# A change to a kernel

A Trainium2 kernel in raw Bass. Each change is traced through the code before it is run; then its result is given, and at the end why.

## The inputs

From the reference program:

~~~python
D_MODEL = 1024
BATCH = 1
SEQ = 256
DEPTH = 2
GRID_W = 64
NA_HEADS = 8
NA_HEAD_DIM = 64
NA_WIDTH = NA_HEADS * NA_HEAD_DIM
NA_WIN_R = 8
NA_WIN_C = 16
DA_HEADS = 4
DA_HEAD_DIM = 64
DA_V_DIM = 2 * DA_HEAD_DIM
DA_WIDTH = DA_HEADS * DA_V_DIM
MIX_WIDTH = NA_WIDTH + DA_WIDTH
IN_COLS = 4 * NA_WIDTH + 4 * DA_WIDTH
Q_BLOCK = 128
T5_BUCKETS = 32
T5_MAX_EXACT = 8
T5_MAX_DIST = 128
NORM_EPS = 1e-6
SUBLN_EPS = 1e-5
N_MEM = 256
N_MIXERS = 3
HEAD_DIM = 64
MIX_HEADS = 12
MIX_WIDTH_2 = MIX_HEADS * HEAD_DIM
XA_HEADS = 4
XA_WIDTH = XA_HEADS * HEAD_DIM
OUT_IN = MIX_WIDTH_2 + XA_WIDTH
ROPE_THETA = 500000.0
ROT_DIM = HEAD_DIM // 4
LN_EPS = 1e-5
RMS_EPS = 1e-6
DEEPNORM_ALPHA = (2.0 * DEPTH) ** 0.25
DEEPNORM_BETA = (8.0 * DEPTH) ** -0.25
NSA_KV_HEADS = 4
NSA_GROUP = MIX_HEADS // NSA_KV_HEADS
NSA_KV_WIDTH = NSA_KV_HEADS * HEAD_DIM
CMP_LEN = 32
CMP_STRIDE = 16
CMP_HIDDEN = 128
SEL_BLOCK = 64
SEL_TOPK = 16
WINDOW = 512
NSA_QBLOCK = 32
MLA_Q_RANK = 256
MLA_V = 64
def setup_inputs(seed=0):
    out = dict(first_inputs(seed))
    for name, value in second_inputs(seed + 1).items():
        if name != "x":
            out[name + "_2"] = value
    return out
def setup_inputs(seed=0):
    import zlib
    import numpy as np
    out = dict(_drawn_inputs(seed))
    spreads = {}
    factors = {'norm_g': 3.612,
     'na_rpb': 4.175,
     'subln_g': 8.0,
     'final_g': 4.54,
     'nsa_cmp_pe_2': 5.167,
     'mla_q_norm_2': 8.0,
     'mla_kv_norm_2': 8.0,
     'moe_b_grp_2': 7.693,
     'moe_b_exp_2': 6.194}
    for name, (base, spread) in spreads.items():
        noise = np.random.default_rng([zlib.crc32(name.encode()), seed]).standard_normal(out[name].shape)
        drawn = base * np.exp(spread * noise) if base else spread * noise
        out[name] = __import__('jax').numpy.asarray(drawn.astype(out[name].dtype))
    for name, factor in factors.items():
        out[name] = (out[name] * factor).astype(out[name].dtype)
    return out
~~~

## The kernel

This version passes the check below. Parts that the changes do not touch are left out, as marked.

~~~python
import math
from contextlib import ExitStack
import concourse.bass as bass
import numpy as np
from concourse import mybir
F32 = mybir.dt.float32
I32 = mybir.dt.int32
ALU = mybir.AluOpType
ACT = mybir.ActivationFunctionType
AX = mybir.AxisListType
P = 128
S = 256
D = 1024
NC = D // P
NEG = -1.0e30
LOW = -3.0e38
DEPTH = 2
ALPHA = (2.0 * DEPTH) ** 0.25
# ... lines 19 to 24 stand in the diff
    def __init__(self, sem):
        self.sem = sem
        self.n = 0
        self.todo = []
        self.known = {}
    def wait(self, *toks):
        for tok in toks:
            for sem, value in tok:
                if self.known.get(id(sem), 0) < value:
                    self.known[id(sem)] = value
                    self.todo.append(lambda e, sem=sem, value=value: e.wait_ge(sem, value))
# ... lines 36 to 49 stand in the diff
class Buf:
    def __init__(self, mem):
        self.ap = mem[tuple(slice(None) for _ in mem.shape)]
        self.free = []
class Ring:
    def __init__(self, bufs):
        self.bufs = bufs
        self.i = 0
    def get(self):
        b = self.bufs[self.i % len(self.bufs)]
        self.i += 1
        return b
def build_program(nc, T, out):
    with ExitStack() as ctx:
        def sb(name, shape, dt=F32):
            return ctx.enter_context(nc.sbuf_tensor(name, shape, dt))
        def sem(name):
            return ctx.enter_context(nc.semaphore(name))
        pe, dve, act, pool, sp = (Queue(sem("s_" + n)) for n in ("pe", "dve", "act", "pool", "sp"))
        banks = [Buf(ctx.enter_context(nc.psum_tensor(f"ps{i}", [P, 512], F32))) for i in range(8)]
        ringA, ringT, ringO = Ring(banks[0:4]), Ring(banks[4:6]), Ring(banks[6:8])
        x = sb("x", [P, 2, D])
# ... lines 72 to 80 stand in the diff
        mv = sb("mv", [P, 2, 2, S])
        gb = sb("gb", [P, 2, D])
        small = sb("small", [P, 1024])
        st = sb("st", [P, 1536])
        ident = sb("ident", [P, P])
        caus = sb("caus", [P, S])
        ringSb = Ring([Buf(sb(f"sb{i}", [P, 2, S])) for i in range(3)])
        ringE = Ring([Buf(sb(f"e{i}", [P, 2, S])) for i in range(4)])
        ringP = Ring([Buf(sb(f"p{i}", [P, 2, S])) for i in range(2)])
        slots = [sb(f"w{i}", [P, 4096]) for i in range(NSLOT)]
        slot_sem = [sem(f"s_w{i}") for i in range(NSLOT)]
        cols = [0]
        def stat(n):
            cols[0] += n
            assert cols[0] <= 1536
            return st[:, cols[0] - n:cols[0]]
        scol = [0]
# ... lines 98 to 102 left out
        def load(pairs, *toks, q=None):
            s = sem(f"s_l{nload[0]}")
            nload[0] += 1
            for dst, src in pairs:
                (q or act).dma(dst, src, s, *toks)
            return [(s, 16 * len(pairs))]
        units = []
        def w_unit(src, c0, n):
            chunks = src.shape[0] // P
            def f(slot):
                return [(slot[:, 0:chunks * n].rearrange("p (c n) -> p c n", n=n),
                         src.rearrange("(c p) n -> p c n", p=P)[:, :, c0:c0 + n])]
            units.append(f)
        def kv_unit(slot):
            v = slot[:, :].rearrange("p (c k j d) -> p c k j d", c=NC, k=4, j=2)
            return [(v[:, c, :, j, :], T["nsa_w_in_2"][0, P * c:P * c + P, 768 + 256 * j:1024 + 256 * j].rearrange("p (k d) -> p k d", k=4))
                    for j in range(2) for c in range(NC)]
        def cmp_unit(slot):
            return [(slot[64 * j:64 * j + 64, :].rearrange("p (l n) -> p l n", l=32),
                     T["nsa_cmp_w1_2"][0, j].rearrange("(l d) n -> d l n", d=64)) for j in range(2)]
        def uq_unit(slot):
            return [(slot[:, 0:2304].rearrange("p (c n) -> p c n", c=2),
                     T["mla_w_uq_2"][0].rearrange("(c p) n -> p c n", p=P)),
                    (slot[:, 2304:3840], T["mla_w_ukv_2"][0])]
        for l in range(DEPTH):
            for u in range(8):
                w_unit(T["w_in"][l], 512 * u, 512)
            for u in range(2):
                w_unit(T["w_out"][l], 512 * u, 512)
        for l in range(DEPTH):
            w_unit(T["mem_w_kv_2"][l], 0, 512)
        for l in range(DEPTH):
            if l == 0:
                for c0, n in ((0, 384), (384, 384), (768, 512), (1280, 512), (1792, 512), (2304, 292)):
                    if c0 == 768:
                        units.append(kv_unit)
                    else:
                        w_unit(T["nsa_w_in_2"][0], c0, n)
                units.append(cmp_unit)
            else:
                w_unit(T["mla_w_in_2"][0], 0, 416)
                w_unit(T["mla_w_in_2"][0], 416, 256)
# ... lines 145 to 154 stand in the diff
        def fetch(u, toks):
            if u < len(units):
                k = u % NSLOT
                for dst, src in units[u](slots[k]):
                    sp.dma(dst, src, slot_sem[k], toks)
                    landed[k] += 16
                ready[u] = [(slot_sem[k], landed[k])]
        def weights(n=None, chunks=NC):
            u = taken[0]
            taken[0] += 1
            w = slots[u % NSLOT]
            if n:
                w = w[:, 0:chunks * n].rearrange("p (c n) -> p c n", n=n)
            return u, w, ready[u]
        def done(u, toks):
            fetch(u + NSLOT, toks)
        def group(pairs, out_ap, *toks):
            pe.wait(*toks)
            for i, (l, r) in enumerate(pairs):
                fn = I(nc.tensor.matmul, out_ap, l, r, start=(i == 0), stop=(i == len(pairs) - 1))
                if i == len(pairs) - 1:
                    return pe.run(fn)
                pe.quiet(fn)
        def flip(out_ap, in_ap):
            k = in_ap.shape[0]
            return I(nc.tensor.transpose, out_ap, in_ap, ident[0:k, 0:k])
        turn = [0]
        def evac(out_ap, in_ap, *toks, scale=None, eng=None):
            turn[0] += 1
            if eng is None:
                eng = act if turn[0] % 2 else dve
            if eng is act:
                return act.run(I(nc.scalar.activation, out_ap, in_ap, ACT.Copy, scale=1.0 if scale is None else scale), *toks)
            if scale is None:
                return dve.run(I(nc.vector.tensor_copy, out_ap, in_ap), *toks)
            return dve.run(I(nc.vector.tensor_scalar, out_ap, in_ap, scale, None, ALU.mult), *toks)
        def flip_all(src, dst, nch, *toks, gain=None):
            got = []
            for c2 in range(0, nch, 2):
                n = min(2, nch - c2)
                b = ringT.get()
                pe.wait(b.free, *toks)
                for i in range(n):
                    for t in range(2):
                        fn = flip(b.ap[:, (i * 2 + t) * P:(i * 2 + t + 1) * P], src[:, t, (c2 + i) * P:(c2 + i + 1) * P])
                        if i == n - 1 and t == 1:
                            tok = pe.run(fn)
                        else:
                            pe.quiet(fn)
                if gain is None:
                    b.free = evac(dst[:, c2:c2 + n, :], b.ap[:, 0:n * S].rearrange("p (c s) -> p c s", c=n), tok)
# ... lines 206 to 209 left out
                got = got + b.free
# ... lines 211 to 255 left out
        oneh.free = t1
        scr = nc.dram_tensor("t5_scratch", (P, 2048), F32, kind="Internal").ap()
        t_y = load([(scr, u5)], t_u5)
# ... lines 259 to 280 left out
        def attention(jobs):
            def scores(j):
                j["E"], j["sum"], j["tE"] = [], [], []
                for q, k in j["parts"]:
                    b = ringA.get()
                    bs = b.ap.rearrange("p (t k) -> p t k", t=2)
                    pe.wait(b.free, *j["toks"])
                    for t in range(2):
                        n = P if j["causal"] and t == 0 else S
                        fn = I(nc.tensor.matmul, bs[:, t, 0:n], q(t), k[:, 0:n], start=True, stop=True)
                        tok = pe.run(fn) if t else pe.quiet(fn)
                    mx, nm, sm = stat2("mx"), stat2("nm"), stat2("sm")
                    if j["bias"]:
                        z = ringSb.get()
                        src = z.ap
# ... lines 296 to 301 left out
                    else:
                        z = b
                        src = bs
# ... lines 305 to 307 left out
                    E = ringE.get()
# ... lines 309 to 318 left out
            def turned(j):
                E = j["E"][0]
# ... lines 321 to 344 left out
                pe.wait(b.free, tE)
                todo = [(0, 0), (0, 1), (1, 1)] if j["causal"] else [(0, 0), (0, 1), (1, 0), (1, 1)]
                for i, (kc, t) in enumerate(todo):
                    fn = flip(b.ap[:, (kc * 2 + t) * P:(kc * 2 + t + 1) * P], E.ap[:, t, kc * P:(kc + 1) * P])
                    tok = pe.run(fn) if i == len(todo) - 1 else pe.quiet(fn)
                E.free = tok
                PT = ringP.get()
# ... lines 352 to 359 left out
            def values(j):
                b = ringO.get()
                PT, dv = j["PT"], j["dv"]
                pe.wait(b.free, j["tPT"])
# ... lines 364 to 381 left out
        def cols_T(w, c0, n, rhs, dst, scale, tw, *toks):
            got = []
            for c2 in range(0, n // P, 2):
# ... lines 385 to 390 left out
                got = got + b.free
# ... lines 392 to 405 left out
        def project_out(t_y, add):
            t_T = flip_all(y, hT.ap, NC, t_y, hT.free)
            for half in range(2):
                u, w, tw = weights(512)
# ... lines 410 to 417 left out
        for l in range(DEPTH):
# ... lines 419 to 429 left out
            t_h = flip_all(xn.ap, hT.ap, NC, t1, hT.free, t_const, gain=ng[:, 8 * l:8 * l + 8])
            xn.free = t_h
            t_pr = []
            for a in range(2):
                for i in range(2):
                    u, w, tw = weights(512)
# ... lines 436 to 438 left out
                for i in range(2):
                    u, w, tw = weights(512)
                    if i == 0:
                        got = []
                        act.wait(t_vv)
                        dve.wait(t_vv)
                        tok = rows(w, 0, 512, hT.ap, tw, copy_rows(lambda t: vv[:, t, 512 * a:512 * a + 512], got), t_h)
                        t_pr = t_pr + got
                    else:
# ... lines 448 to 451 left out
                        t_gate = []
# ... lines 453 to 456 left out
            for t in range(2):
                gv = sg[:, t, 512:1024].rearrange("p (h d) -> p h d", h=4)
                t_G = pool.run(I(nc.gpsimd.tensor_tensor,
                    gv, gv, sub[:, 128 * l:128 * l + 128].unsqueeze(1).broadcast_to([P, 4, 128]), ALU.mult), t_gate, t_sub)
            jobs = []
            t_out = []
# ... lines 463 to 504 left out
            def add(t, half, ps, tok):
# ... lines 506 to 512 left out
            t_y = hT.free
        rstd, tok = row_rstd(lambda t: x[:, t, :], D, 1e-6, t_x)
        t_g = load([(gb[:, 0, :], T["final_g"].partition_broadcast(P))], t_out)
# ... lines 516 to 519 left out
        xn.free = tok
# ... lines 521 to 524 left out
        for l in range(DEPTH):
            u, w, tw = weights(512)
            g, _ = cols_T(w, 0, 256, memT, mkT[:, l], None, tw, t_mT)
            got = []
# ... lines 529 to 534 left out
        t1 = load([(pos_i[:, :], T["posT"])])
        t1 = dve.run(I(nc.vector.tensor_copy, posf, pos_i[:, :]), t1)
# ... lines 537 to 548 left out
        for part in range(3):
            c = float(np.float32(rest)) if part == 2 else float(np.floor(rest * 2.0 ** (7 + 11 * part)) / 2.0 ** (7 + 11 * part))
            rest -= c
            t2 = dve.run(I(nc.vector.scalar_tensor_tensor, out=ang, in0=kf, scalar=-c, in1=ang, op0=ALU.mult, op1=ALU.add), t2)
        t2 = dve.run(I(nc.vector.tensor_scalar, ang[:, :, 1, :], ang[:, :, 1, :], math.pi / 2, None, ALU.add), t2)
        t2 = dve.run(I(nc.vector.tensor_scalar, ang, ang, 3.1415925, -3.1415925, ALU.min, ALU.max), t2)
        t_trig = act.run(I(nc.scalar.activation, trig, ang, ACT.Sin), t2)
        def rope(view, heads, half, f0, tmp, tsl, np_, *toks):
            nt = view.shape[1]
            sn = trig[0:np_, tsl, 0, f0:f0 + half].unsqueeze(2).broadcast_to([np_, nt, heads, half])
            cs = trig[0:np_, tsl, 1, f0:f0 + half].unsqueeze(2).broadcast_to([np_, nt, heads, half])
            a, b = view[:, :, :, 0:half], view[:, :, :, half:2 * half]
            n = nt * heads * half
            tm = [tmp[0:np_, i * n:(i + 1) * n].rearrange("p (t h d) -> p t h d", t=nt, h=heads) for i in range(4)]
            for t in range(nt):
                for o, i0, i1 in ((0, a, cs), (1, b, sn), (2, a, sn), (3, b, cs)):
                    tok = dve.run(I(nc.vector.tensor_tensor, tm[o][:, t], i0[:, t], i1[:, t], ALU.mult), t_trig, *toks)
            for t in range(nt):
                dve.run(I(nc.vector.tensor_tensor, a[:, t], tm[0][:, t], tm[1][:, t], ALU.subtract), tok)
                tok2 = dve.run(I(nc.vector.tensor_tensor, b[:, t], tm[2][:, t], tm[3][:, t], ALU.add), tok)
            return tok2
        def layer_norm(i, j, t_z, z):
            t_gl = load([(gb[:, 0, :], T["ln_g_2"][i, j].partition_broadcast(P)),
                         (gb[:, 1, :], T["ln_b_2"][i, j].partition_broadcast(P))], gb_free_box[0])
            mv2, rstd = stat(4), stat(2)
            for t in range(2):
                bs = stat(12)
                for h in range(2):
                    tok = dve.run(I(nc.vector.bn_stats, bs[:, 6 * h:6 * h + 6], z[:, t, 512 * h:512 * h + 512]), t_z)
                tok = dve.run(I(nc.vector.bn_aggr, mv2[:, 2 * t:2 * t + 2], bs), tok)
            tok = rsqrt(rstd, mv2[:, 1:4:2], 1.0, 1e-5, tok)
            got = []
            for t in range(2):
                tk = dve.run(I(nc.vector.tensor_scalar, z[:, t, :], z[:, t, :], mv2[:, 2 * t:2 * t + 1], rstd[:, t:t + 1],
                                                           ALU.subtract, ALU.mult), tok)
                tk = dve.run(I(nc.vector.tensor_tensor, z[:, t, :], z[:, t, :], gb[:, 0, :], ALU.mult), tk, t_gl)
                got = got + dve.run(I(nc.vector.tensor_tensor, x[:, t, :], z[:, t, :], gb[:, 1, :], ALU.add), tk)
            gb_free_box[0] = got
            return got
        gb_free_box = [gb_free]
        def cross_jobs(l, q_of, t_q, t_ok, t_out):
            jobs = []
            for h in range(4):
                def finish(ps, r, tok, h=h):
                    for t in range(2):
                        c = slice(768 + 64 * h, 832 + 64 * h)
                        tk = dve.run(I(nc.vector.tensor_scalar, y[:, t, c], ps[:, t, :], r.ap[:, t:t + 1], None, ALU.mult), tok, t_ok)
                    r.free = tk
                    t_out.extend(tk)
                    return tk
                o, c = 64 * (h % 2), h // 2
                jobs.append(dict(parts=[(lambda t, o=o, c=c: q_of[o:o + 64, c, t * P:(t + 1) * P], mkT[o:o + 64, l, c, :])],
                                 bias=None, causal=False, scale=1.0, lam=None, v=lambda kc, h=h: mv[:, l, kc, 64 * h:64 * h + 64],
                                 dv=64, toks=[t_q, t_mem], finish=finish))
            return jobs
# ... lines 604 to 620 stand in the diff
                a = W[:, used[0]:used[0] + n]
                used[0] += n
                if len(dims) == 2:
                    return a.rearrange("p (a b) -> p a b", a=dims[0])
                if len(dims) == 3:
                    return a.rearrange("p (a b c) -> p a b c", a=dims[0], b=dims[1])
                return a
            chain = [tok + t_rw + t_const]
            def v(fn):
                chain[0] = dve.run(fn, chain[0])
            lg = tmp(2, 20)
            v(I(nc.vector.tensor_tensor, lg, b.ap[:, 0:40].rearrange("p (t n) -> p t n", t=2),
                                        rb.unsqueeze(1).broadcast_to([P, 2, 20]), ALU.add))
            b.free = chain[0]
            one_to_four = tmp(4)
            for i in range(4):
                v(I(nc.vector.memset, one_to_four[:, i:i + 1], float(4 - i)))
            o4 = one_to_four.unsqueeze(1).broadcast_to([P, 2, 4])
            def softmax4(src):
                m, ee, s, r, p = tmp(2), tmp(2, 4), tmp(2), tmp(2), tmp(2, 4)
                v(I(nc.vector.tensor_reduce, m, src, AX.X, ALU.max))
                v(I(nc.vector.tensor_tensor, ee, src, m.unsqueeze(2).broadcast_to([P, 2, 4]), ALU.subtract))
                chain[0] = act.run(I(nc.scalar.activation, ee, ee, ACT.Exp), chain[0])
                v(I(nc.vector.tensor_reduce, s, ee, AX.X, ALU.add))
                v(I(nc.vector.reciprocal, r, s))
                v(I(nc.vector.tensor_tensor, p, ee, r.unsqueeze(2).broadcast_to([P, 2, 4]), ALU.mult))
                return p
            def first_max(p):
                m, q, k, o = tmp(2), tmp(2, 4), tmp(2), tmp(2, 4)
                v(I(nc.vector.tensor_reduce, m, p, AX.X, ALU.max))
                v(I(nc.vector.tensor_tensor, q, p, m.unsqueeze(2).broadcast_to([P, 2, 4]), ALU.is_equal))
                v(I(nc.vector.tensor_tensor, q, q, o4, ALU.mult))
                v(I(nc.vector.tensor_reduce, k, q, AX.X, ALU.max))
                v(I(nc.vector.tensor_tensor, o, o4, k.unsqueeze(2).broadcast_to([P, 2, 4]), ALU.is_equal))
                return m, o
            pg = softmax4(lg[:, :, 0:4])
            gp, og = first_max(pg)
            sel, le = tmp(2, 16), tmp(2, 4)
            for t in range(2):
                v(I(nc.vector.tensor_tensor, sel[:, t].rearrange("p (g e) -> p g e", g=4),
                                                 lg[:, t, 4:20].rearrange("p (g e) -> p g e", g=4),
                                                 og[:, t].unsqueeze(2).broadcast_to([P, 4, 4]), ALU.mult))
            v(I(nc.vector.tensor_reduce, le, sel.rearrange("p t (g e) -> p t e g", g=4), AX.X, ALU.add))
            pe4 = softmax4(le)
            m1, o1 = first_max(pe4)
            pm = tmp(2, 4)
            v(I(nc.vector.scalar_tensor_tensor, out=pm, in0=o1, scalar=-4.0, in1=pe4, op0=ALU.mult, op1=ALU.add))
            m2, o2 = first_max(pm)
            s12 = tmp(2)
            v(I(nc.vector.tensor_tensor, s12, m1, m2, ALU.add))
            v(I(nc.vector.reciprocal, s12, s12))
            g1, g2 = tmp(2), tmp(2)
            for m, g, o in ((m1, g1, o1), (m2, g2, o2)):
                v(I(nc.vector.tensor_tensor, g, m, s12, ALU.mult))
# ... lines 675 to 753 stand in the diff
            def add(t, half, ps, tok):
                c = slice(512 * half, 512 * half + 512)
                tk = dve.run(I(nc.vector.scalar_tensor_tensor, out=xn.ap[:, t, c], in0=x[:, t, c], scalar=ALPHA, in1=ps,
                                                              op0=ALU.mult, op1=ALU.add), tok, xn.free)
                t_z.extend(tk)
                return tk
            project_out(t_out, add)
            return layer_norm(l, 0, t_z, xn.ap)
        t_T = flip_all(x, hT.ap, NC, t_x, hT.free)
        QN = nat[:, 0:2560].rearrange("p (t n) -> p t n", t=2)
        t_n = []
        act.wait(t_nat)
        dve.wait(t_nat)
        for G in range(2):
            u, w, tw = weights(384)
            def use(t, ps, tok, G=G):
                dst = QN[:, t, 384 * G:384 * G + 384].rearrange("p (i g d) -> p g i d", i=3, g=2)
                tk = evac(dst, ps.rearrange("p (g i d) -> p g i d", g=2, i=3), tok, scale=0.125)
                t_n.extend(tk)
                return tk
            tok = rows(w, 0, 384, hT.ap, tw, use, t_T)
            done(u, tok)
        u, w, tw = weights(512)
        kc = qk[:, 10:16, :].rearrange("p a b -> p (a b)")[:, 0:5 * 272].rearrange("p (h s) -> p h s", h=5)
        t_kc = pool.run(I(nc.gpsimd.memset, kc, 0.0), t_out)
        t_pe = load([(kc[64 * j:64 * j + 64, 4, 0:32], T["cmp_peT"][j]) for j in range(2)], t_kc)
        for h2 in range(2):
            b = ringA.get()
            for i in range(2):
                h = 2 * h2 + i
                tok = group([(w[:, c, P * h:P * h + P], hT.ap[:, c, :]) for c in range(NC)],
                            b.ap[:, i * S:(i + 1) * S], b.free, tw, t_T)
            b.free = evac(kc[:, 2 * h2:2 * h2 + 2, 0:S], b.ap.rearrange("p (h s) -> p h s", h=2), tok, t_kc)
            t_pe = t_pe + b.free
        done(u, tok)
        for k in range(2):
            u, w, tw = weights(512)
            def use(t, ps, tok, k=k):
                tk = evac(QN[:, t, 768 + 256 * k:1024 + 256 * k], ps[:, 0:256], tok, eng=act)
                t_n.extend(tk)
                tk = evac(vv[:, t, 256 * k:256 * k + 256], ps[:, 256:512], tok, tk, eng=act)
                t_n.extend(tk)
                return tk
            tok = rows(w, 0, 512, hT.ap, tw, use, t_T)
            done(u, tok)
        u, w, tw = weights(292)
# ... lines 800 to 804 left out
        tok = rows(w, 0, 36, hT.ap, tw, use, t_T)
        xqT = v5[:, :, :].rearrange("p h m -> p (h m)")[:, 0:512].rearrange("p (c s) -> p c s", c=2)
        t_xq, tok = cols_T(w, 36, 256, hT.ap, xqT, 0.125, tw, t_T, t_out)
        done(u, tok)
        hT.free = tok
        t1 = rope(QN.rearrange("p t (h d) -> p t h d", d=64), 20, 8, 0, xn.ap.rearrange("p a b -> p (a b)"), slice(0, 2), P, t_n, xn.free)
        t_qT = flip_all(QN, qk[:, 0:10, :], 10, t1, t_out)
        xn.free = t_qT
        u, w1, tw = weights()
# ... lines 814 to 833 left out
        b.free = t1 = evac(kcn[0:15, :], b.ap[0:15, 0:256], tok, t_trig, eng=act)
        t1 = rope(kcn[0:15, :].rearrange("p (t h d) -> p t h d", t=1, h=4), 4, 8, 0, sg[:, 1, 512:1024], slice(2, 3), 15, t1)
# ... lines 836 to 839 left out
        b.free = t_kcT = evac(kcT[:, :, 0:15], b.ap[:, 0:32].rearrange("p (c n) -> p c n", c=2)[:, :, 0:15], tok, eng=act)
# ... lines 841 to 854 left out
        b1.free = b2.free = t_v
        def slot_of(h):
            G, r = h // 6, h % 6
# ... lines 858 to 865 left out
        toks = []
        for g2 in range(2):
# ... lines 868 to 910 left out
        xn.free = t_EC + tok2
# ... lines 912 to 934 left out
        t_nat_box[0] = t_qT
        t_x = residual(0, t_out2)
        t_x = moe(0, t_x)
        t_T = flip_all(x, hT.ap, NC, t_x, hT.free)
        cn = sg[:, 0, 160:160 + 832].rearrange("p (t n) -> p t n", t=2)
        t_n = []
        act.wait(t_out2)
        dve.wait(t_out2)
        u, w, tw = weights(416)
        got = []
        tok = rows(w, 0, 416, hT.ap, tw, copy_rows(lambda t: cn[:, t, :], got), t_T, t_trig)
        done(u, tok)
        u, w, tw = weights(256)
        t_xq, tok = cols_T(w, 0, 256, hT.ap, xqT, 0.125, tw, t_T, t_out2)
        done(u, tok)
        hT.free = tok
# ... lines 951 to 960 left out
        t1 = pool.run(I(nc.gpsimd.memset, kr[:, :, 0:64], 0.0), xn.free)
        t1 = t1 + act.run(I(nc.scalar.activation, kr[:, :, 64:96], cn[:, :, 384:416], ACT.Copy), got, xn.free)
        t1 = rope(kr[:, :, 64:96].rearrange("p t (h d) -> p t h d", h=1), 1, 16, 8, xn.ap[:, 0, 128:1024], slice(0, 2), P, t1)
# ... lines 964 to 967 left out
        b.free = t_kr = evac(krT[64:96, :], b.ap[64:96, 0:S], tok, eng=act)
        u, w, tw = weights()
# ... lines 970 to 994 left out
        t1 = rope(QM.rearrange("p t (h d) -> p t h d", d=96)[:, :, :, 64:96], 12, 16, 8, gb.rearrange("p a b -> p (a b)"), slice(0, 2), P, t_qn, gb_free_box[0])
# ... lines 996 to 1004 left out
        xn.free = t_k
        jobs = []
        t_out3 = []
        for h in range(12):
            def finish(ps, r, tok, h=h):
                for t in range(2):
                    c = slice(64 * h, 64 * h + 64)
                    tk = dve.run(I(nc.vector.tensor_scalar, y[:, t, c], ps[:, t, :], r.ap[:, t:t + 1], None, ALU.mult), tok, t_y)
# ... lines 1013 to 1015 left out
            jobs.append(dict(parts=[(lambda t, h=h: qk[0:96, h, t * P:(t + 1) * P], KT(h, 0, 96))], bias=cbias, causal=True,
                             scale=1.0 / math.sqrt(96.0), lam=None, v=lambda kc, h=h: vv[:, kc, 64 * h:64 * h + 64], dv=64,
                             toks=[t_q, t_k], finish=finish))
        jobs += cross_jobs(1, xqT, t_xq, t_y, t_out3)
        attention(jobs)
        hT.free = t_out3
        t_nat_box[0] = t_q
        t_x = residual(1, t_out3)
        t_x = moe(1, t_x)
        s_out = sem("s_out")
        sp.dma(out[0].rearrange("(t p) d -> p t d", p=P), x[:, :, :], s_out, t_x)
        sp.wait([(s_out, 16)])
        block = ctx.enter_context(nc.Block())
        @block.sync
        def _(e):
            sp.emit(e)
        @block.tensor
        def _(e):
            pe.emit(e)
        @block.vector
        def _(e):
            dve.emit(e)
        @block.scalar
        def _(e):
            act.emit(e)
        @block.gpsimd
        def _(e):
            pool.emit(e)
_INS = ["x", "norm_g", "w_in", "lambda_q1", "lambda_k1", "lambda_q2", "lambda_k2", "subln_g", "t5_table", "w_out",
        "final_g", "mem_2", "positions_2", "nsa_w_in_2", "nsa_cmp_pe_2", "nsa_cmp_w1_2", "nsa_cmp_w2_2", "mla_w_in_2",
        "mla_q_norm_2", "mla_w_uq_2", "mla_kv_norm_2", "mla_w_ukv_2", "mem_w_kv_2", "w_out_2", "ln_g_2", "ln_b_2",
        "moe_w_grp_2", "moe_b_grp_2", "moe_w_exp_2", "moe_b_exp_2", "moe_w_gate_2", "moe_w_up_2", "moe_w_down_2"]
def shape_constants():
    c = {}
    c["c_ident"] = np.eye(P, dtype=np.float32)
    q, k = np.arange(P)[:, None], np.arange(P)[None, :]
    c["c_caus"] = np.concatenate([np.zeros((P, P)), np.where(k <= q, 0.0, NEG)], 1).astype(np.float32)
    col = np.arange(64)
    lo = np.clip(col - 8, 0, 48)[:, None]
    ok = (col[None, :] >= lo) & (col[None, :] < lo + 16)
    c["c_na"] = np.tile(np.where(ok, 0.0, NEG), (2, 1)).astype(np.float32)
    end = np.arange(16) * 16 + 31
    tok = (np.arange(2)[None, :] * P + np.arange(P)[:, None])[:, :, None]
    ok = end[None, None, :] <= tok
    c["c_cmadd"] = np.where(ok, 0.0, NEG).astype(np.float32).reshape(P, 32)
# ... lines 1061 to 1066 stand in the diff
    bucket = np.where(a < 8, a, 7 + sum((a >= b).astype(np.int64) for b in (8, 12, 16, 23, 32, 46, 64, 91)))
    bucket = bucket + np.where(rel > 0, 16, 0)
    c["c_onehot"] = (np.arange(32)[:, None] == bucket[None, :]).astype(np.float32)
    return c
def kernel(**inputs):
    import numpy as _np
    import concourse.bacc as _bacc
    from concourse import mybir as _mybir
    from concourse.bass_utils import run_bass_kernel_spmd as _run
    nc = _bacc.Bacc("TRN2", target_bir_lowering=False, num_devices=1)
    data = {n: _np.ascontiguousarray(inputs[n]) for n in _INS}
    rpb = _np.asarray(inputs["na_rpb"])[:, :, 4:11, :]
    data["rpb_pad"] = _np.pad(rpb, ((0, 0), (0, 0), (0, 0), (48, 49)))
    data["norm_gT"] = _np.ascontiguousarray(data.pop("norm_g").reshape(2, NC, P).transpose(2, 0, 1).reshape(P, 2 * NC))
    data["cmp_peT"] = _np.ascontiguousarray(data.pop("nsa_cmp_pe_2")[0].transpose(0, 2, 1))
    data["mla_gT"] = _np.ascontiguousarray(_np.concatenate(
        [data.pop("mla_q_norm_2")[0], data.pop("mla_kv_norm_2")[0]]).reshape(3, P).T)
    pos = data.pop("positions_2")[0]
    ends = _np.pad(pos[31::16], (0, P - 15))
    data["posT"] = _np.ascontiguousarray(_np.stack([pos[0:P], pos[P:S], ends], 1))
    data.update(shape_constants())
    arrays, args = {}, {}
    for n, a in data.items():
        arrays[f"in_{n}"] = a
        args[n] = nc.dram_tensor(f"in_{n}", a.shape, _mybir.dt.from_np(a.dtype), kind="ExternalInput").ap()
    out = nc.dram_tensor("out_0", (1, S, D), F32, kind="ExternalOutput").ap()
# ... lines 1093 to 1095 left out
~~~

## The check

Each version is built for the chip and then run in the instruction-level simulator with its race detector on. The run must end, and the outputs must be finite and agree with the reference within bounds. A version can fail by a data race, a semaphore race, a deadlock, NaN or inf, wrong values, a read of memory that it has not written, or a refusal by the build. The simulator fills memory that was never written with NaN and refuses most reads of bytes that still belong to an earlier tile.

## Change 1, to the kernel above

~~~diff
--- before.py
+++ after.py
@@ -19,6 +19,8 @@
 NSLOT = 5
 MASK_COLS = 64
 E_N = 16
+CAP = 96
+NBLK = -(-S // CAP)
 def I(fn, *args, **kw):
     return lambda: fn(*args, **kw)
 class Queue:
@@ -36,14 +38,40 @@
     def run(self, fn, *toks):
         self.wait(*toks)
         self.n += 1
-        self.todo.append(lambda e: fn().then_inc(self.sem, 1))
-        return [(self.sem, self.n)]
+        sem = self.sem
+        self.todo.append(lambda e: fn().then_inc(sem, 1))
+        return [(sem, self.n)]
     def quiet(self, fn, *toks):
         self.wait(*toks)
         self.todo.append(lambda e: fn())
     def dma(self, dst, src, sem, *toks):
         self.wait(*toks)
         self.todo.append(lambda e: e.dma_start(dst, src).then_inc(sem, 16))
+    def flag(self, ap, most, *toks):
+        box = []
+        self.wait(*toks)
+        self.todo.append(lambda e: box.append(e.value_load(ap, min_val=0, max_val=most)))
+        self.box = box
+    def begin(self, sem):
+        self.outer = (self.todo, self.sem, self.n, dict(self.known))
+        self.todo, self.sem, self.n = [], sem, 0
+    def end(self, limit):
+        if self.n:
+            self.wait([(self.sem, self.n)])
+        body = self.todo
+        self.todo, self.sem, self.n, self.known = self.outer
+        box = self.box
+        def branch(e):
+            with e.If(box[0] > limit):
+                for fn in body:
+                    fn(e)
+        self.todo.append(branch)
+        if self.n:
+            self.wait([(self.sem, self.n)])
+        self.n += 1
+        sem = self.sem
+        self.todo.append(lambda e: e.sem_inc(sem, 1))
+        return [(sem, self.n)]
     def emit(self, eng):
         for fn in self.todo:
             fn(eng)
@@ -72,9 +100,9 @@
         hT = Buf(sb("hT", [P, NC, S]))
         xn = Buf(sb("xn", [P, 2, D]))
         qk = sb("qk", [P, 16, S])
-        vv = sb("vv", [P, 2, D])
+        vy = sb("vy", [P, 4, D])
+        vv, y = vy[:, 0:2, :], vy[:, 2:4, :]
         sg = sb("sg", [P, 2, D])
-        y = sb("y", [P, 2, D])
         nat = sb("nat", [P, 3072])
         v5 = sb("v5", [P, 4, 384])
         mkT = sb("mkT", [P, 2, 2, S])
@@ -145,10 +173,12 @@
                 units.append(uq_unit)
             for u in range(2):
                 w_unit(T["w_out_2"][l], 512 * u, 512)
-            for e in range(E_N):
-                w_unit(T["moe_w_gate_2"][l, e], 0, 512)
-                w_unit(T["moe_w_up_2"][l, e], 0, 512)
-                w_unit(T["moe_w_down_2"][l, e], 0, 1024)
+            for e in range(E_N + 1):
+                if e < E_N:
+                    w_unit(T["moe_w_gate_2"][l, e], 0, 512)
+                    w_unit(T["moe_w_up_2"][l, e], 0, 512)
+                if e:
+                    w_unit(T["moe_w_down_2"][l, e - 1], 0, 1024)
         landed = [0] * NSLOT
         ready = {}
         taken = [0]
@@ -604,17 +634,21 @@
         def cbias(t):
             return caus[:, P:S] if t == 0 else caus[:, :]
         def moe(l, t_x):
-            rw = nat[:, 0:160].rearrange("p (c n) -> p c n", n=20)
-            rb = nat[:, 160:180]
+            tail = v5[:, :, :].rearrange("p h m -> p (h m)")[:, 512:1536]
+            rw = tail[:, 0:160].rearrange("p (c n) -> p c n", n=20)
+            rb = tail[:, 160:180]
+            below, ones, iota = tail[:, 192:320], tail[:, 320:448], tail[:, 448:448 + CAP]
             t_rw = load([(rw[:, :, 0:4], T["moe_w_grp_2"][l].rearrange("(c p) n -> p c n", p=P)),
                          (rw[:, :, 4:20], T["moe_w_exp_2"][l].rearrange("(c p) n -> p c n", p=P)),
                          (rb[:, 0:4], T["moe_b_grp_2"][l].partition_broadcast(P)),
-                         (rb[:, 4:20], T["moe_b_exp_2"][l].partition_broadcast(P))], t_nat_box[0])
+                         (rb[:, 4:20], T["moe_b_exp_2"][l].partition_broadcast(P)),
+                         (below, T["c_below"]), (ones, T["c_ones"]), (iota, T["c_iota"])], t_tail[0])
             t_T = flip_all(x, hT.ap, NC, t_x, hT.free)
             b = ringT.get()
             for t in range(2):
                 tok = group([(hT.ap[:, c, t * P:(t + 1) * P], rw[:, c, :]) for c in range(NC)], b.ap[:, 20 * t:20 * t + 20], b.free, t_rw, t_T)
-            W = nat[:, 192:1024]
+            t_logit = tok
+            W = tail[:, 576:1024]
             used = [0]
             def tmp(*dims):
                 n = int(np.prod(dims))
@@ -675,79 +709,171 @@
                 v(I(nc.vector.tensor_tensor, g, g, gp, ALU.mult))
                 v(I(nc.vector.tensor_tensor, o, o, g.unsqueeze(2).broadcast_to([P, 2, 4]), ALU.mult))
             v(I(nc.vector.tensor_tensor, o1, o1, o2, ALU.add))
-            gate = tmp(2, 16)
-            for t in range(2):
-                v(I(nc.vector.tensor_tensor, gate[:, t].rearrange("p (g e) -> p g e", g=4),
-                                                 og[:, t].unsqueeze(2).broadcast_to([P, 4, 4]),
-                                                 o1[:, t].unsqueeze(1).broadcast_to([P, 4, 4]), ALU.mult))
-            t_gate = chain[0]
-            bg, bu = banks[4], banks[5]
-            tb = Ring([banks[6], banks[7]])
-            acc = banks[0:4]
-            steps = [(e, t) for e in range(E_N) for t in range(2)]
-            ww = {}
-            state = {}
-            def up(i):
-                e, t = steps[i]
-                if t == 0:
-                    ww[e] = [weights(512), weights(512), weights(1024, 4)]
-                (ug, wg, tg), (uu, wu, tu), _ = ww[e]
-                tok_g = group([(hT.ap[:, c, t * P:(t + 1) * P], wg[:, c, :]) for c in range(NC)], bg.ap, bg.free, tg, t_T)
-                hs = ringSb.get()
-                hsf = hs.ap[:, :, :].rearrange("p a b -> p (a b)")
-                bg.free = t_s = act.run(I(nc.scalar.activation, hsf, bg.ap, ACT.Silu), tok_g, hs.free)
-                tok_u = group([(hT.ap[:, c, t * P:(t + 1) * P], wu[:, c, :]) for c in range(NC)], bu.ap, bu.free, tu)
-                hh = ringE.get()
-                hhf = hh.ap[:, :, :].rearrange("p a b -> p (a b)")
-                bu.free = hs.free = t_h = dve.run(I(nc.vector.scalar_tensor_tensor,
-                    out=hhf, in0=hsf, scalar=gate[:, t, e:e + 1], in1=bu.ap, op0=ALU.mult, op1=ALU.mult), tok_u, t_s, t_gate, hh.free)
-                if t == 1:
-                    done(ug, tok_g)
-                    done(uu, tok_u)
-                    hT.free = tok_u
-                state[i] = (hh, hhf, t_h)
-            def down(i):
-                e, t = steps[i]
-                hh, hhf, t_h = state[i]
-                b = tb.get()
-                pe.wait(b.free, t_h)
-                for f in range(4):
-                    fn = flip(b.ap[:, f * P:(f + 1) * P], hhf[:, f * P:(f + 1) * P])
-                    tok = pe.run(fn) if f == 3 else pe.quiet(fn)
-                hh.free = tok
-                PT = ringP.get()
-                pT = PT.ap[:, :, :].rearrange("p a b -> p (a b)")
-                b.free = t_p = evac(pT, b.ap, tok, PT.free)
-                ud, wd, td = ww[e][2]
-                pe.wait(t_p, td)
-                for half in range(2):
-                    a = acc[2 * t + half]
-                    if e == 0:
-                        pe.wait(a.free)
-                    for f in range(4):
-                        fn = I(nc.tensor.matmul,
-                            a.ap, pT[:, f * P:(f + 1) * P], wd[:, f, 512 * half:512 * half + 512],
-                            start=(e == 0 and f == 0), stop=(e == E_N - 1 and f == 3))
-                        tok = pe.run(fn) if (f == 3 and half == 1) else pe.quiet(fn)
-                PT.free = tok
-                if t == 1:
-                    done(ud, tok)
-                return tok
-            for i in range(len(steps) + 1):
-                if i < len(steps):
-                    up(i)
-                if i >= 1:
-                    tok = down(i - 1)
-            t_z = []
-            for t in range(2):
-                for half in range(2):
-                    a = acc[2 * t + half]
-                    c = slice(512 * half, 512 * half + 512)
-                    a.free = dve.run(I(nc.vector.scalar_tensor_tensor,
-                        out=xn.ap[:, t, c], in0=x[:, t, c], scalar=ALPHA, in1=a.ap, op0=ALU.mult, op1=ALU.add), tok, xn.free)
-                    t_z = a.free
-            t_nat_box[0] = t_gate + tok
-            return layer_norm(l, 1, t_z, xn.ap)
+            b = ringT.get()
+            pe.wait(b.free, chain[0])
+            pe.quiet(I(nc.tensor.matmul, b.ap[:, 0:4], below, og[:, 0], start=True, stop=True))
+            tok = group([(ones, og[:, 0]), (below, og[:, 1])], b.ap[:, 4:8])
+            tok = group([(ones, og[:, 0]), (ones, og[:, 1])], b.ap[:, 8:12])
+            rank, place, most = tmp(2, 4), tmp(2), tmp(1)
+            chain[0] = chain[0] + tok
+            v(I(nc.vector.tensor_tensor, rank, b.ap[:, 0:8].rearrange("p (t g) -> p t g", t=2), og, ALU.mult))
+            v(I(nc.vector.tensor_reduce, place, rank, AX.X, ALU.add))
+            v(I(nc.vector.tensor_reduce, most, b.ap[:, 8:12], AX.X, ALU.max))
+            b.free = chain[0]
+            v(I(nc.vector.tensor_copy, count_i[:, :], most))
+            t_route = chain[0]
+            qf = qk[:, :, :].rearrange("p a b -> p (a b)")
+            GS = 4 * CAP
+            Sel = qf[:, 0:2 * GS].rearrange("p (t n) -> p t n", t=2)
+            SelT = qf[0:CAP, 2 * GS:2 * GS + 1024].rearrange("p (g s) -> p g s", g=4)
+            G = qf[:, 2 * GS + 1024:6 * GS + 1024].rearrange("p (e n) -> p e n", e=4)
+            xg = nat[:, 0:NC * GS].rearrange("p (c n) -> p c n", c=NC)
+            z = xn.ap
+            yg2 = [hT.ap[0:CAP, 4 * i:4 * i + 4, :].rearrange("p a b -> p (a b)") for i in range(2)]
+            bgr, bur, byr, bsr = Ring(banks[0:2]), Ring(banks[2:4]), banks[4:6], Ring(banks[6:8])
+            def block(blk, get, put, t_free, t_z):
+                pl = place
+                t1 = t_route
+                if blk:
+                    pl = tmp(2)
+                    t1 = dve.run(I(nc.vector.tensor_scalar, pl, place, -float(CAP * blk), None, ALU.add), t1)
+                for t in range(2):
+                    for g in range(4):
+                        t_sel = dve.run(I(nc.vector.tensor_scalar, Sel[:, t, CAP * g:CAP * g + CAP], iota, pl[:, t:t + 1],
+                                          og[:, t, g:g + 1], ALU.is_equal, ALU.mult), t1, t_free)
+                t_g = []
+                for c in range(NC):
+                    b = bgr.get() if c % 2 else bur.get()
+                    tok = group([(x[:, t, P * c:P * c + P], Sel[:, t, :]) for t in range(2)], b.ap[:, 0:GS], b.free, t_sel)
+                    b.free = evac(xg[:, c, :], b.ap[:, 0:GS], tok, t_free)
+                    t_g = t_g + b.free
+                t_G = []
+                for e in range(4):
+                    b = bgr.get() if e % 2 else bur.get()
+                    tok = group([(o1[:, t, e:e + 1].broadcast_to([P, P]), Sel[:, t, :]) for t in range(2)], b.ap[:, 0:GS], b.free)
+                    b.free = evac(G[:, e, :], b.ap[:, 0:GS], tok)
+                    t_G = t_G + b.free
+                t_ST = []
+                for g2 in range(0, 4, 2):
+                    b = bsr.get()
+                    for g in range(2):
+                        for t in range(2):
+                            tok = pe.run(flip(b.ap[0:CAP, (2 * g + t) * P:(2 * g + t + 1) * P],
+                                              Sel[:, t, CAP * (g2 + g):CAP * (g2 + g) + CAP]), b.free)
+                    b.free = evac(SelT[:, g2:g2 + 2, :], b.ap[0:CAP, :].rearrange("p (g s) -> p g s", g=2), tok)
+                    t_ST = t_ST + b.free
+                state = {}
+                zt = [t_z]
+                def up(i):
+                    g, e = i // 4, i % 4
+                    xs = slice(CAP * g, CAP * g + CAP)
+                    def product(bank, w, tw):
+                        pe.wait(bank.free, tw, t_g)
+                        for f in range(4):
+                            tok = group([(w[:, c, P * f:P * f + P], xg[:, c, xs]) for c in range(NC)],
+                                        bank.ap[:, CAP * f:CAP * f + CAP])
+                        return tok
+                    bg, bu = bgr.get(), bur.get()
+                    ug, wg, tg = get(512)
+                    tok_g = product(bg, wg, tg)
+                    put(ug, tok_g)
+                    hs = ringSb.get()
+                    hsf = hs.ap.rearrange("p a b -> p (a b)")[:, 0:GS]
+                    t_s = act.run(I(nc.scalar.activation, hsf, bg.ap[:, 0:GS], ACT.Silu), tok_g, hs.free)
+                    bg.free = t_s
+                    hv = hsf.rearrange("p (f s) -> p f s", f=4)
+                    t_s = pool.run(I(nc.gpsimd.tensor_tensor, hv, hv, G[:, e, xs].unsqueeze(1).broadcast_to([P, 4, CAP]), ALU.mult), t_s, t_G)
+                    uu, wu, tu = get(512)
+                    tok_u = product(bu, wu, tu)
+                    put(uu, tok_u)
+                    hh = ringE.get()
+                    hhf = hh.ap.rearrange("p a b -> p (a b)")[:, 0:GS]
+                    bu.free = hs.free = dve.run(I(nc.vector.tensor_tensor, hhf, hsf, bu.ap[:, 0:GS], ALU.mult), tok_u, t_s, hh.free)
+                    state[i] = (hh, hhf, hs.free)
+                def down(i):
+                    g, e = i // 4, i % 4
+                    hh, hhf, t_h = state[i]
+                    ud, wd, td = get(1024, 4)
+                    pe.wait(t_h, td)
+                    for half in range(2):
+                        a = byr[half]
+                        if e == 0:
+                            pe.wait(a.free)
+                        for f in range(4):
+                            fn = I(nc.tensor.matmul, a.ap[0:CAP, :], hhf[:, CAP * f:CAP * f + CAP], wd[:, f, 512 * half:512 * half + 512],
+                                   start=(e == 0 and f == 0), stop=(e == 3 and f == 3))
+                            tok = pe.run(fn) if f == 3 else pe.quiet(fn)
+                    hh.free = tok
+                    put(ud, tok)
+                    if e == 3:
+                        yg = yg2[g % 2]
+                        for half in range(2):
+                            t_y = act.run(I(nc.scalar.activation, yg[:, 512 * half:512 * half + 512], byr[half].ap[0:CAP, :], ACT.Copy),
+                                          tok, state.get(("y", g - 2), t_logits))
+                            byr[half].free = t_y
+                        state["yg", g] = t_y
+                def scatter(g):
+                    yg = yg2[g % 2]
+                    got = []
+                    for t in range(2):
+                        for half in range(2):
+                            c = slice(512 * half, 512 * half + 512)
+                            b = bsr.get()
+                            tok = group([(SelT[:, g, P * t:P * t + P], yg[:, c])], b.ap, b.free, t_ST, state["yg", g])
+                            if blk == 0 and g == 0:
+                                b.free = dve.run(I(nc.vector.scalar_tensor_tensor, out=z[:, t, c], in0=x[:, t, c], scalar=ALPHA, in1=b.ap,
+                                                   op0=ALU.mult, op1=ALU.add), tok, zt[0])
+                            else:
+                                b.free = dve.run(I(nc.vector.tensor_tensor, z[:, t, c], b.ap, z[:, t, c], ALU.add), tok, zt[0])
+                            got = got + b.free
+                    state["y", g] = tok
+                    zt[0] = got[-1:]
+                for i in range(E_N + 2):
+                    if i < E_N:
+                        up(i)
+                    if i >= 2 and (i - 2) % 4 == 3:
+                        scatter((i - 2) // 4)
+                    if 1 <= i <= E_N:
+                        down(i - 1)
+                return zt[0] + state["y", 3]
+            t_logits = hT.free = t_logit
+            t_z = block(0, weights, done, t_nat_box[0], xn.free)
+            bufs = banks + ringSb.bufs + ringE.bufs + ringP.bufs
+            before = [b.free for b in bufs]
+            queues = (pe, dve, act, pool, sp)
+            for q, n in zip(queues, ("pe", "dve", "act", "pool", "sp")):
+                q.flag(count_i[0:1, 0:1], S, t_route)
+                q.begin(sem(f"s_{n}{l}"))
+            room = vy[:, :, :].rearrange("p a b -> p (a b)")
+            s_room = sem(f"s_room{l}")
+            state = dict(n=0, free=t_z)
+            order = []
+            for i in range(E_N + 1):
+                if i < E_N:
+                    order += [(T["moe_w_gate_2"][l, i], 512), (T["moe_w_up_2"][l, i], 512)]
+                if i:
+                    order.append((T["moe_w_down_2"][l, i - 1], 1024))
+            def get(n, chunks=NC):
+                src, cols = order[state["n"] % len(order)]
+                state["n"] += 1
+                w = room.rearrange("p (c n) -> p c n", n=n)
+                sp.dma(w, src.rearrange("(c p) n -> p c n", p=P), s_room, state["free"])
+                return None, w, [(s_room, 16 * state["n"])]
+            def put(u, toks):
+                state["free"] = toks
+            for blk in range(1, NBLK):
+                t_z2 = block(blk, get, put, t_z if blk == 1 else t_z2, t_z if blk == 1 else t_z2)
+            t_past = []
+            for q in queues:
+                t_past = t_past + q.end(CAP)
+            for b, f in zip(bufs, before):
+                b.free = f + t_past
+            t_z = t_z + t_past
+            hT.free = t_z
+            t_nat_box[0] = t_tail[0] = t_z
+            return layer_norm(l, 1, t_z, z)
+        t_tail = [t_out]
+        count_i = ctx.enter_context(nc.sbuf_tensor("count_i", [P, 1], I32))
         t_nat_box = [t_nat]
         def residual(l, t_out):
             t_z = []
@@ -1061,6 +1187,9 @@
     c["c_cmone"] = ok.astype(np.float32).reshape(P, 32)
     i8 = np.float32(500000.0) ** (-np.arange(0, 16, 2, dtype=np.float32) / np.float32(16))
     i16 = np.float32(10000.0) ** (-np.arange(0, 32, 2, dtype=np.float32) / np.float32(32))
+    c["c_below"] = (q < k).astype(np.float32)
+    c["c_ones"] = np.ones((P, P), np.float32)
+    c["c_iota"] = np.tile(np.arange(CAP, dtype=np.float32), (P, 1))
     c["c_inv"] = np.tile(np.concatenate([i8, i16])[None, :], (P, 1)).astype(np.float32)
     rel = np.arange(512) - 255
     a = np.abs(rel)
~~~

### Trace

1. The hunks in order.
 - `CAP = 96`, `NBLK = -(-256 // 96)` = 3.
 - Queue: `run` captures its semaphore; `flag`, `begin` and `end` put a body behind a runtime `If`.
 - `vv` and `y` become halves of `vy`.
 - Units: the down weights move one expert later.
 - `moe`: router data move from `nat` to columns 512 to 1535 of `v5`.
 - The expert loop becomes gather, experts and scatter over 96-slot groups. It uses `qk`, `nat`, `hT`, `xn`, banks 0 to 7, `ringSb` and `ringE`. Blocks 1 and 2 sit inside the `If`, with weights streamed to `vy` on `s_room`.
 - `count_i` and `t_tail` are added, and three constants.

2. Space. In bytes per partition: x, hT, xn 24576; qk 16384; vy 16384; sg 8192; nat 12288; v5 6144; mkT and mv 8192; gb 8192; small 4096; st 6144; ident 512; caus 1024; rings 18432; slots 81920. The sum is 212480, against about 212,800. `vy` equals the two old tensors, so growth is `count_i` alone: 4 bytes, or a little more if padded. Allocations in left-out lines are not visible. The visible total leaves about 350 bytes.

3. View sizes. `xg` takes 8*384 = 3072 columns, exactly `nat`. In `qk` (4096): Sel 0:768, SelT 768:1792, G 1792:3328. In the 1024-column tail: rw 0:160, rb to 180, below 192:320, ones 320:448, iota 448:544, W 576:1024, so 448 columns for `tmp`. The draws are lg 40, o4 4, softmax 22, first_max 20, sel and le 40, softmax 22, first_max 20, pm 8, first_max 20, s12 2, g1 and g2 4, rank, place and most 11, `pl` twice 4. That is 217, and no overlap appears.

4. Who writes the new constants before they are read? `below`, `ones` and `iota` ride in the `t_rw` load. The logits group waits `t_rw` on PE, and `chain` starts with it on DVE. In `shape_constants`, `q` and `k` are still the aranges of the `c_caus` line, so `below[q,k]` is 1 for q<k. Used as lhsT it counts earlier tokens. The second half adds `(ones, og[:, 0])`. Ranks are exact integers.

5. Routing bank. Three closed groups write columns 0:4, 4:8 and 8:12. Each `start=True` clears the bank's bits but not its data, as the Trainium skill's PSUM page states, and no earlier group adds again. DVE reads after `chain[0] + tok`, and `b.free` is set after the `most` reduction. Clean.

6. Gather. Sel is `(iota == pl) * og`, with two float32 [P,1] scalars. For block 1, `pl = place - 96`; negative values and values above 95 match nothing. The xg matmuls have K = 128 and N = 384, within a bank. c=0 uses bank 2, c=1 bank 0, c=2 bank 3, c=7 bank 1; each `b.free` is waited. G uses `o1[..].broadcast_to([P, P])` as stationary, giving the gate of each slot on all partitions. PE has already waited `t_sel`, which is later on DVE than the last write of `o1`.

7. SelT. `flip` of [128,96] gives [96,128]; a bank's four pieces fill 512 columns, so the evacuation of `[0:CAP, :]` reads only written words.

8. Weight order against units. Consumption: i=0 gate0, up0; i=1 gate1, up1, down0; i=15 gate15, up15, down14; i=16 down15. The new unit loop lists exactly that, as does `order` (48 entries). `put` is called in the same order, so `fetch(u + 5)` reuses slots in turn. SP cannot wait on a token that a later fetch must produce.

9. Experts. Four product groups fill columns 0:384 of a bank. `act` writes `hsf`, Pool multiplies by G in SBUF after `t_s, t_G`, and DVE multiplies by the up bank after `tok_u` and Pool's token. Pool touches no PSUM. Expert i = 4g+e uses `xg` slots of group g and gate e, which agrees with the old `(g e)` gate. `bg.free` keeps the Silu token, the last read of that bank.

10. Down and scatter. Banks 4 and 5 accumulate 16 matmuls over e=0..3. Could another start clear those bits midway? Scatter uses only banks 6 and 7, and products use 0 to 3. At e=0 `a.free` is waited. Group 0's `yg` is written at i=4, and scatter(0) runs at i=5; scatter(3) runs at i=17, after down(15). `yg2[0]` is rewritten for g=2 at i=12 after `state["y", 0]`, set at i=5. Group 0 writes ALPHA*x plus its part into z, and later groups add after `zt[0]`. One operand is PSUM.

11. Overwriting `hT`. `yg` waits `t_logits`, the last logits matmul. In block 1 a fresh `state` falls back to the same token; are block 0's scatter reads ordered? Block 1's Sel waits `t_z`, which contains `state["y", 3]`; PE then waits `t_sel`, and the act copy waits a later PE token. Ordered. The same chain covers G, read by Pool, SelT and xg.

12. The `If`. Every queue loads `count_i` after `t_route`, with equal data, so all take the same side. Inside, `run` counts on fresh semaphores, and `end` drains that count. `known` is copied at `begin` and restored, so a skipped body cannot suppress a needed later wait. Then the outer count is awaited before `sem_inc`, so no earlier increment of that semaphore is loose. SP has n = 0 and simply increments once. Whether `value_load`, `If` and `sem_inc` accept these arguments is builder behaviour and not printed.

13. Does a body token escape a skipped body? `bufs` covers all banks, `ringSb`, `ringE` and `ringP`; each `free` is reset to `f + t_past`. `hT.free`, the boxes and the layer norm use the outer `t_z + t_past`. `t_z2` is not used afterwards. None escapes.

14. `s_room`. Each DMA waits `state["free"]`, the PE token of the previous consumer, which itself waited the full 16*n. Only one DMA is in flight, so the Trainium skill's warning about two in-flight DMAs sharing a semaphore is not met. The first waits block 0's `t_z`, after residual's reads of `y` and attention's reads of `vv`. The views are [P,8,512] and [P,4,1024], matching the sources. If block 1 runs, later writers of `vv` and `y` follow PE work on x, which follows `t_past`.

15. Longer-lived data. `qk`, all of `nat` and the `v5` tail are now overwritten. Printed uses are rebuilt per layer: `QN` is fully turned at `t_qT`, and `xqT` is only columns 0:512. The tail load in MoE 0 waits `t_out`, and in MoE 1 `t_tail`. Any tail use in lines 841 to 854 or 951 to 1004 is left out and gives no finding.

16. Weighing. No printed line shows a missing wait, a stale operand, an uneven branch or a wrong index. The riskiest new access is the `s_room` stream into `vy` inside the branch. `sp.dma(w, ..., s_room, state["free"])` closes it from within, and `q.end(CAP)` folded into `t_z` closes it afterwards. The remaining risk is the hidden use of the `v5` tail and the builder's branch calls. The forecast is a pass.

Verdict before the run: it passes the check (chance of passing: 77 in 100).

### Result

The version passed the check.

## Why change 1 passed

A near version failed with a semaphore race:

~~~text
SemaphoreRace: Pool (I-14454) increments semaphore 103:s_pool from 66 to 67 and is not ordered after DVE (I-11967)'s wait for it >= 65, which can be met by Pool (I-14370) (incremented it to 65) and also by this update: on hardware the wait may pass after either.
~~~

From that version to this one:

~~~diff
--- before.py
+++ after.py
@@ -67,4 +67,6 @@
                     fn(e)
         self.todo.append(branch)
+        if self.n:
+            self.wait([(self.sem, self.n)])
         self.n += 1
         sem = self.sem
~~~

The place that could most easily have broken is the join after the `If`. `end` restores the outer semaphore and then raises it with `e.sem_inc(sem, 1)`, which is not attached to any engine instruction. The outer work before it, block 0's `pool.run(I(nc.gpsimd.tensor_tensor, hv, hv, ...` included, raises the same semaphore on completion. The line `self.wait([(self.sem, self.n)])` after `self.todo.append(branch)` lets the increment go only once all of that work is counted.

The near version lacks just that wait. Its message has Pool raise `s_pool` from 66 to 67 while DVE's wait for >= 65, meant for Pool I-14370, could be met by that update too. Block 0 runs 16 Pool multiplies, one per expert. So 66 is likely the last of them, 65 the one before, and 67 the `sem_inc`; the message names the ids but not their source lines.

The rule that decides the case is behind the message: an increment that a wait did not count, but that could also meet it, must be ordered after that wait or after the increments that the wait counted. The Trainium skill's PSUM page gives the ground: a sequencer instruction waits only for earlier ones to be dispatched, not completed. The body's own count, `self.wait([(self.sem, self.n)])` under the private semaphore, is inside the `If`, so it does not cover the outer one when the body is skipped.

On a chip. No chip run of this version is shown, and a pass in the simulator leaves that open.

The trace in hindsight. The forecast was right. Step 12 decided it: it quoted the outer count "awaited before `sem_inc`" and drew the right conclusion, although step 16 named the `s_room` stream as the riskiest place. One statement in step 12 is false in part: "SP has n = 0 and simply increments once". By the printed lines that holds at the first `moe`; `end` then sets SP's count to 1, so the second `moe` adds a wait for 1. The pass settles the doubts about space, the builder's branch calls and the hidden uses of the `v5` tail for this run. Whether the branch body ran is not printed, so blocks 1 and 2 count as not run. Steps 2, 12 and 15 rested in part on left-out lines or unprinted builder behaviour.

To carry over. When work is moved behind a runtime branch and joined by a bare `sem_inc` on a semaphore that engine instructions also raise on completion, check that the `sem_inc` is ordered, for each wait it could meet, after that wait or after the increments that the wait counted; a queue that first waits for its own full count ensures this.
